# A change to a kernel

A Trainium2 kernel in raw Bass. Each change is traced through the code before it is run; then its result is given, and at the end why.

## The inputs

From the reference program:

~~~python
D_MODEL = 2048
BATCH = 1
SEQ = 256
DEPTH = 1
N_META = 16
GRID_W = 64
Q_BLOCK = 128
HEAD_DIM = 128
MIX_WIDTH = D_MODEL
A_WIDTH = MIX_WIDTH // 2
A_HEADS = A_WIDTH // HEAD_DIM
A_KV_HEADS = 2
A_GROUP = A_HEADS // A_KV_HEADS
B_WIDTH = MIX_WIDTH - A_WIDTH
B_V_DIM = HEAD_DIM
B_QK_DIM = HEAD_DIM // 2
B_HEADS = B_WIDTH // B_V_DIM
ROPE_THETA = 10000.0
NORM_EPS = 1e-6
A_Q_COLS = A_HEADS * HEAD_DIM
A_KV_COLS = A_KV_HEADS * HEAD_DIM
A_GATE_COLS = A_WIDTH
B_QK_COLS = B_HEADS * 2 * B_QK_DIM
B_V_COLS = B_HEADS * B_V_DIM
B_GATE_COLS = B_WIDTH
IN_PROJ_SIZES = (A_Q_COLS, A_KV_COLS, A_KV_COLS, A_GATE_COLS,
                 B_QK_COLS, B_QK_COLS, B_V_COLS, B_GATE_COLS)
IN_PROJ_WIDTH = sum(IN_PROJ_SIZES)
SPLIT_POINTS = tuple(int(c) for c in np.cumsum(IN_PROJ_SIZES)[:-1])
CHUNK = 64
LEFT_CHUNKS = 8
BAND = LEFT_CHUNKS + 1
N_HEADS = 16
HEAD_DIM_2 = 64
ATTN_WIDTH = N_HEADS * HEAD_DIM_2
MAX_REL = 128
POOL_WINDOWS = (2, 4, 8, 16)
EPS = 1e-6
def setup_inputs(seed=0):
    out = dict(first_inputs(seed))
    for name, value in second_inputs(seed + 1).items():
        if name != "x":
            out[name + "_2"] = value
    return out
def setup_inputs(seed=0):
    import zlib
    import numpy as np
    out = dict(_drawn_inputs(seed))
    spreads = {}
    factors = {'q_norm_g': 8.0,
     'k_norm_g': 8.0,
     'lambda_q1': 2.761,
     'lambda_k2': 8.0,
     'subln_g': 3.221,
     'post_norm_g': 3.805,
     'norm_mix_2': 7.481,
     'rel_bias_2': 30.648,
     'pool_scale_2': 8.0,
     'norm_ffn_2': 21.121,
     'norm_final_2': 7.42}
    for name, (base, spread) in spreads.items():
        noise = np.random.default_rng([zlib.crc32(name.encode()), seed]).standard_normal(out[name].shape)
        drawn = base * np.exp(spread * noise) if base else spread * noise
        out[name] = __import__('jax').numpy.asarray(drawn.astype(out[name].dtype))
    for name, factor in factors.items():
        out[name] = (out[name] * factor).astype(out[name].dtype)
    return out
~~~

## The kernel

This version passes the check below. Parts that the changes do not touch are left out, as marked.

~~~python
import numpy as np
import concourse.bass as bass
from concourse import mybir
from concourse.alu_op_type import AluOpType as ALU
F32 = mybir.dt.float32
F32R = mybir.dt.float32r
ACT = mybir.ActivationFunctionType
AX = mybir.AxisListType.X
P = 128
D = 2048
KT = D // P
TOK = 256
TT = TOK // P
# ... lines 14 to 16 left out
CW = 512
# ... lines 18 to 22 left out
SCALE_B = 0.125
# ... lines 24 to 26 left out
FF_CHUNKS = DFF // CW
# ... lines 28 to 36 left out
Q_LOOP = Q_FF + 3
LOOPS = FF_CHUNKS - 2
Q_TAIL = Q_LOOP + 3 * LOOPS
# ... lines 40 to 45 left out
U_TAIL = U_LOOP + 8 * LOOPS
# ... lines 47 to 57 left out
XT_PARTS = ((0, 2), (2, 4), (4, 8), (8, 12), (12, 16))
# ... lines 59 to 69 left out
    return 16 <= n < ITEMS1
GATE_STEPS = ((11, 6), (12, 2), (12, 3))
G_X, G_Y, G_H1, G_POOL, G_ATT, G_MERGED, G_H2, G_FF = 0, 8, 16, 24, 28, 32, 40, 48
# ... lines 73 to 81 stand in the diff
    def __init__(self, engine, sem):
        self.engine, self.sem, self.n = engine, sem, 0
    def step(self, instruction):
        instruction.then_inc(self.sem, 1)
        self.n = self.n + 1
        return self.n
    def after(self, n):
        self.engine.wait_ge(self.sem, n)
def build(nc, t, out):
    from contextlib import ExitStack
    ctx = ExitStack()
    with ctx:
        base = (nc.sbuf_base + 63) // 64 * 64
        top = [base]
        def place(name, shape, dt=F32, at=None):
            size = 4 * int(np.prod(shape[1:]))
            if at is None:
                at = top[0]
                top[0] = at + (size + 31) // 32 * 32
            return nc.alloc_sbuf_tensor_at(name, shape, dt, offset=at)
        raw = place("raw", [P, 4, 4, CW])
        whi = place("whi", [P, 4, 2, CW], F32R)
        wlo = place("wlo", [P, 4, 2, CW], F32R)
        xres = place("xres", [P, TT, D])
        o_ybuf = top[0]
        ybuf = place("ybuf", [P, TT, D])
        o_h = top[0]
        hboth = place("hboth", [P, 2, KT, TOK], F32R)
        hhi, hlo = hboth[:, 0], hboth[:, 1]
# ... lines 111 to 117 left out
        ident, gcol = start_c[:, 0:P], start_c[:, P:P + 56]
# ... lines 119 to 171 left out
        gates = place("gates", [P, KT, TOK], at=o_ybuf)
        gate_now = place("gate_now", [P, 4, TOK], at=o_stg)
        msum = place("msum", [P, 4, TOK], at=o_p)
# ... lines 175 to 180 stand in the diff
        sqj = place("sqj", [P, CW], at=o_ybuf + 8192)
        outb = place("outb", [P, TT, D], at=o_r)
        invc = place("invc", [P, 4, 16], at=o_s + 2048)
        pair = [ctx.enter_context(nc.psum_tensor(f"acc{p}", [P, TT, CW], F32)) for p in range(2)]
        acc = [[pair[p][:, i, :] for i in range(TT)] for p in range(2)]
        sbank = [ctx.enter_context(nc.psum_tensor(f"scores{i}", [P, CW], F32)) for i in range(2)]
        aux = [ctx.enter_context(nc.psum_tensor(f"aux{i}", [P, CW], F32)) for i in range(2)]
# ... lines 188 to 196 left out
        ssy = st[:, 60:68].rearrange("p (i c) -> p i c", c=4)
        rp = st[:, 68:70]
# ... lines 199 to 202 left out
        sso = st[:, 92:100].rearrange("p (i c) -> p i c", c=4)
        r4 = st[:, 100:102]
        def sem(name):
            return ctx.enter_context(nc.semaphore(name))
        raw_in = [sem(f"raw_in{u}") for u in range(4)]
        hi_ready, lo_ready, piece_used = sem("hi_ready"), sem("lo_ready"), sem("piece_used")
        stat_hi, stat_ready = sem("stat_hi"), sem("stat_ready")
        meta_scaled, meta_hi, meta_stat = sem("meta_scaled"), sem("meta_hi"), sem("meta_stat")
        rows_taken = sem("rows_taken")
        aux_ready = sem("aux_ready")
# ... lines 213 to 216 left out
        lam_in, grow_in, poolw_in, gfin_in = sem("lam_in"), sem("grow_in"), sem("poolw_in"), sem("gfin_in")
        bias2_in = sem("bias2_in")
        out_done = sem("out_done")
        squares1, var1, rstd1 = sem("squares1"), sem("var1"), sem("rstd1")
        rope_tables, zeroed, half_set, lam_sums, lam_exp, lam_ready = (
            sem("rope_tables"), sem("zeroed"), sem("half_set"), sem("lam_sums"), sem("lam_exp"), sem("lam_ready"))
        evicted = sem("evicted")
        turned = sem("turned")
        rbc_ready = sem("rbc_ready")
        scores_ready, biased, negmax, exped, probs = sem("scores_ready"), sem("biased"), sem("negmax"), sem("exped"), sem("probs")
        pt_ready, osq, ovar, attended, y_scaled = sem("pt_ready"), sem("osq"), sem("ovar"), sem("attended"), sem("y_scaled")
        alibi_ready, rope_squares, roped = sem("alibi_ready"), sem("rope_squares"), sem("roped")
        qk_taken = sem("qk_taken")
        silu_a, gated = sem("silu_a"), sem("gated")
        ysq, post_scaled, yvar, yrstd, h1_ready, h1sq, h1var, h1rstd = (
            sem("ysq"), sem("post_scaled"), sem("yvar"), sem("yrstd"), sem("h1_ready"), sem("h1sq"), sem("h1var"),
            sem("h1rstd"))
        mask_set, pooled, gate_b, merged_a, merged = (
# ... lines 235 to 246 stand in the diff
        def block_taken(b, half=1):
            return (evicted, EVICTED[b]) if b in EVICTED else (turned, TURNED[b, half])
        def use_taken(n):
            if n < U_MIX:
                blocks = [(b, h) for b in range(Q_MIX) for h in range(2) if use_of(b, h) == n]
                b, half = blocks[-1]
                if Q_WOUT <= b < Q_W2:
                    return post_scaled, b - Q_WOUT + 1
# ... lines 255 to 261 left out
        def late(pe, q, j, transpose_group, aux_bank, aux_used):
# ... lines 263 to 284 left out
        def stat_home(s):
# ... lines 286 to 300 left out
                return ahi[:, k:k + 2, :], alo[:, k:k + 2, :], None
            if s < G_H2:
                k = 2 * (s - G_MERGED)
# ... lines 304 to 313 stand in the diff
        def evict2(act, prev, banks, pieces):
            act.wait_ge(piece_used, pieces)
            if prev == 4:
                act.wait_ge(h1rstd, 1)
            for i in range(TT):
                done = nc.scalar.activation(v2[:, i, (prev - 4) * CW:(prev - 3) * CW], banks[i][:], ACT.Copy, scale=r2[:, i:i + 1])
            done.then_inc(evicted, 1)
        def sigmoid_a(act, c):
            act.wait_ge(turned, TURNED[Q_W2 + 8 + c, "scaled"])
# ... lines 323 to 326 left out
        def branch_sum(dve, c, half, k, done):
            dve.wait_ge(piece_used, 8 * (Q_MIX + 2 * c + 1) + 4 * k + 2 * half + 2)
# ... lines 329 to 336 left out
        def branch_b(dve, chain, c):
# ... lines 338 to 342 left out
            nc.vector.tensor_tensor(y, y, gate_now[:], ALU.add).then_inc(merged, 1)
        @block.tensor
        def _(pe):
            uses = [0]
            free_at = [None, None]
            def aux_bank():
                b = uses[0] % 2
                if free_at[b] is not None:
                    pe.wait_ge(*free_at[b])
                return aux[b]
            def aux_used(name, free):
# ... lines 354 to 359 stand in the diff
                    hi, lo = whi[:, slot, k, :], wlo[:, slot, k, :]
                    for i in range(TT):
                        sh, sl = stat(kt0 + k, i)
                        nc.tensor.matmul(banks[i][:], sh, hi, start=start, stop=False)
                        nc.tensor.matmul(banks[i][:], sh, lo, start=False, stop=False)
                        done = nc.tensor.matmul(banks[i][:], sl, hi, start=False, stop=stop)
                done.then_inc(piece_used, 1)
            def piece_turned(j, banks, hi_of, lo_of, first=None):
                for k in range(2):
                    kt = 2 * j + k
                    if first is not None:
                        pe.wait_ge(*first[k])
                    for c in range(4):
                        o = banks[c // 2][:, c % 2 * TOK:(c % 2 + 1) * TOK]
                        hi, lo = (w[:, j % 4, k, c * P:(c + 1) * P] for w in (whi, wlo))
                        nc.tensor.matmul(o, hi, hi_of[:, kt, 0:TOK], start=kt == 0 and c % 2 == 0, stop=False)
                        nc.tensor.matmul(o, hi, lo_of[:, kt, 0:TOK], start=False, stop=False)
                        done = nc.tensor.matmul(o, lo, hi_of[:, kt, 0:TOK], start=False, stop=kt == KT - 1 and c % 2 == 1)
                done.then_inc(piece_used, 1)
            def piece_halved(j, p):
                for k in range(4):
                    kt = 4 * (j % 4) + k
                    for c in range(2):
                        at = 256 * (k % 2) + c * P
                        hi, lo = (w[:, j % 4, k // 2, at:at + P] for w in (whi, wlo))
# ... lines 385 to 389 left out
            def piece_summed(slot, p, both, kt0, tiles=KT):
                for k in range(4):
                    kt = kt0 + k
                    for c in range(2):
                        at = 256 * (k % 2) + c * P
                        hi, lo = (w[:, slot, k // 2, at:at + P] for w in (whi, wlo))
# ... lines 396 to 436 left out
            def y_stat(kt, i):
                hi, lo = (yhi, ylo) if kt < 8 else (hhi, hlo)
# ... lines 439 to 441 left out
            def transpose_group(s, src, kt):
                bank = aux_bank()
                for k in range(2):
                    for i in range(TT):
                        done = nc.tensor.transpose(bank[:, k * TOK + i * P:k * TOK + (i + 1) * P],
                                                   src[:, i, (kt + k) * P:(kt + k + 1) * P], ident)
                done.then_inc(aux_ready, 1)
                aux_used(("stat", s), (stat_ready, s + 1))
# ... lines 450 to 583 left out
            for c in range(4):
                b = Q_WOUT + c
                for j in range(8):
# ... lines 587 to 589 left out
                            y_group(G_Y + s)
                    if c == 0:
                        pe.wait_ge(stat_ready, G_Y + j + 1)
# ... lines 593 to 606 stand in the diff
                    g = 8 * b + j
                    attention(g)
                    if c == 0 and 1 <= j < 7:
                        h1_chunk(G_H1 + j + 1)
                        transpose_group(G_H1 + j + 1, xres, 2 * (j + 1))
                    if c == 1 and j == 1:
# ... lines 613 to 619 stand in the diff
                        pe.wait_ge(*use_taken(n - 2))
                    pe.wait_ge(lo_ready, g + 1)
# ... lines 622 to 628 stand in the diff
                for half_q in range(2):
                    q = Q_MIX + 2 * c + half_q
                    for j in range(8):
                        g = 8 * q + j
                        late(pe, q, j, transpose_group, aux_bank, aux_used)
# ... lines 634 to 636 left out
                        pe.wait_ge(lo_ready, g + 1)
                        if half_q == 0:
                            piece_summed(g % 4, n % 2, hboth, 4 * (j % 4))
                        else:
                            if c == 0 and j == 0:
                                pe.wait_ge(stat_ready, G_ATT + 4)
# ... lines 643 to 672 left out
            def f_stat(buf):
                return lambda kt, i: (fhi[buf][:, kt, i * P:(i + 1) * P], flo[buf][:, kt, i * P:(i + 1) * P])
            with pe.Fori(0, LOOPS) as i:
# ... lines 676 to 691 left out
                for j in range(8):
                    if j in (0, 4):
                        pe.wait_ge(ff_up_sum, 2 * i + 3 + j // 4)
                    pe.wait_ge(lo_ready, g0 + 16 + j + 1)
                    piece_summed(j % 4, (U_LOOP + j // 4) % 2, hboth, 4 * (j % 4))
            last = FF_CHUNKS - 1
            for j in range(8):
                if j in (0, 4):
                    pe.wait_ge(ff_gate_sum, 2 * last + 1 + j // 4)
                pe.wait_ge(lo_ready, 8 * Q_TAIL + j + 1)
                piece_summed(j % 4, (U_TAIL + j // 4) % 2, hboth, 4 * (j % 4))
            for j in range(8):
                m = j // 2
                if j in (0, 2):
                    pe.wait_ge(ff_up_sum, 2 * last + 1 + m)
                if j in (4, 6):
# ... lines 708 to 721 stand in the diff
                return bass.AP(tensor=ap.tensor, offset=0, ap=[[0, P], [1, n]])
            def quad(q, srcs):
                for u in range(4):
                    sp.wait_ge(lo_ready, 8 * (q - 1) + 2 * u + 2)
                    sp.dma_start(raw[:, u], srcs[u].rearrange("(k p) n -> p k n", p=P)).then_inc(raw_in[u], 16)
            def halved_block(q, w, c0):
                for u in range(4):
                    sp.wait_ge(lo_ready, 8 * (q - 1) + 2 * u + 2)
# ... lines 730 to 732 left out
            def branch_block(q, ws, c0):
                for u in range(4):
                    sp.wait_ge(lo_ready, 8 * (q - 1) + 2 * u + 2)
# ... lines 736 to 743 left out
            first = [w.rearrange("(k p) n -> p k n", p=P) for w in column_block(w1, W1[0][2] * CW)]
            def x_part(c):
                lo, hi = XT_PARTS[c]
# ... lines 747 to 765 left out
            for q in range(1, Q_WOUT):
                c0 = W1[q][2] * CW
# ... lines 768 to 773 left out
            for c in range(12):
# ... lines 775 to 778 left out
                if c == 1:
                    sp.wait_ge(stat_ready, G_Y + 8)
                    sp.dma_start(invc[:], t["invc_t"]).then_inc(poolw_in, 16)
                    sp.dma_start(poolw[:], t["pool_w_2"][0].rearrange("g (k p) e -> p (g k) e", p=P)).then_inc(poolw_in, 16)
# ... lines 783 to 790 left out
            sp.wait_ge(merged, 4)
            sp.dma_start(gfin[:], rows(t["norm_final_2"], D)).then_inc(gfin_in, 16)
            with sp.Fori(0, LOOPS) as i:
                quad(Q_LOOP + 3 * i, row_block(wdn, i * CW))
                halved_block(Q_LOOP + 1 + 3 * i, wgu, DFF + (i + 1) * CW)
                halved_block(Q_LOOP + 2 + 3 * i, wgu, (i + 2) * CW)
# ... lines 797 to 808 stand in the diff
            def split(q, j):
                g = 8 * q + j
                if isinstance(g, int) and g == 0:
                    act.wait_ge(first_in, 16)
                    nc.scalar.activation(whi[:, 0, 0], raw[:, 0, 0], ACT.Copy).then_inc(first_hi, 1)
                    nc.scalar.activation(whi[:, 0, 1], raw[:, 0, 1], ACT.Copy).then_inc(hi_ready, 1)
                    return
                if isinstance(g, int) and g == 1:
# ... lines 817 to 822 stand in the diff
            def stat_group(s):
                hi, _, g = stat_home(s)
# ... lines 825 to 830 stand in the diff
                    for k in range(2):
                        done = nc.scalar.activation(hi[:, k, :], xt[:, 2 * s + k, :], ACT.Copy, scale=gcol[:, g + k:g + k + 1])
                    done.then_inc(stat_hi, 1)
                    return
                act.wait_ge(aux_ready, use["stat", s])
                bank = aux[(use["stat", s] - 1) % 2]
                if g is None:
                    nc.scalar.activation(hi, bank[:], ACT.Copy).then_inc(stat_hi, 1)
                else:
                    nc.scalar.activation(hi[:, 0, :], bank[:, 0:TOK], ACT.Copy, scale=gcol[:, g:g + 1])
                    nc.scalar.activation(hi[:, 1, :], bank[:, TOK:CW], ACT.Copy, scale=gcol[:, g + 1:g + 2]).then_inc(stat_hi, 1)
            def attention_early(g):
                n = item_at(g, 7, 6)
                if n is not None:
                    for i in range(2 if is_a(n) else 1):
                        act.wait_ge(aux_ready, use["pt", n, i])
# ... lines 847 to 854 left out
                if n is not None and is_b(n):
                    act.wait_ge(aux_ready, use["o", n])
                    nc.scalar.activation(junk2[:], aux[(use["o", n] - 1) % 2][:, 0:HD], ACT.Square,
                                         accum_out=sm[:, n, 4:5]).then_inc(osq, 1)
            def attention(g):
                b, a = item_at(g, 4, 3), item_at(g, 3)
                n = a if a is not None and is_a(a) else b if b is not None and not is_a(b) else None
                if n is not None:
                    act.wait_ge(negmax, n + 1)
                    for i in range(2):
                        keys = KEYS if n < ITEMS1 else P * (i + 1)
                        e = pslot(n)[:, i, 0:keys]
                        done = nc.scalar.activation(e, sbank[i][:, 0:KEYS] if is_a(n) else e, ACT.Exp,
                                                    bias=sm[:, n, i:i + 1], scale=SCALE_A if is_a(n) else 1.0,
                                                    accum_out=sm[:, n, 2 + i:3 + i])
# ... lines 870 to 877 left out
            def block1_side(b, j):
                prev = b - 1
                if j == 2 and prev in EVICTED:
# ... lines 881 to 889 left out
                    for i in range(TT):
                        done = nc.scalar.activation(dst[:, i, :], acc[use_of(prev) % 2][i][:], ACT.Silu if what == "gb" else ACT.Copy,
                                                    scale=ss[:, i:i + 1])
# ... lines 893 to 943 left out
            for b in range(Q_WOUT):
                for j in range(8):
# ... lines 946 to 961 left out
                    if b == 1 and j < 2:
                        act.wait_ge(xres_in, 16)
                        nc.scalar.activation((vb, qta)[j][:].rearrange("p a b -> p (a b)")[:, 0:D], xres[:, j, :], ACT.Square,
                                             accum_out=ss[:, j:j + 1]).then_inc(squares1, 1)
# ... lines 966 to 984 left out
            for c in range(4):
                b = Q_WOUT + c
                for j in range(8):
# ... lines 988 to 1000 left out
                    if c and j == 2:
                        y_squares(act, b - 1)
# ... lines 1003 to 1012 stand in the diff
                        stat_group(G_H1 + 7)
                    if c == 0 and j > 2:
                        stat_group(G_H1 + j - 1)
                        if j >= 4:
                            k = j - 4
                            for i in range(TT):
                                act.wait_ge(h1_ready, TT * (k + 1) + i + 1)
                                done = nc.scalar.activation(tmp[:, 0, :], xres[:, i, k * CW:(k + 1) * CW], ACT.Square,
                                                            accum_out=ssx[:, i, k:k + 1])
                                chain.after(chain.step(done)) if (i, k) != (TT - 1, 3) else done.then_inc(h1sq, 1)
                    attention(8 * b + j)
                    prev = c - 1
                    if c in (1, 2) and j == 3:
                        act.wait_ge(h1_ready, 10)
# ... lines 1027 to 1104 left out
            last = FF_CHUNKS - 1
            for j in range(8):
                split(Q_TAIL, j)
                if j == 4:
                    gate_silu(last)
            for j in range(8):
                split(Q_TAIL + 1, j)
                if j == 4:
# ... lines 1113 to 1134 stand in the diff
            def split(q, j):
                g = 8 * q + j
                if isinstance(g, int) and g == 0:
                    for k, (half_hi, half_lo) in enumerate(((first_hi, first_lo), (hi_ready, lo_ready))):
                        dve.wait_ge(half_hi, 1)
# ... lines 1140 to 1152 stand in the diff
                        done = nc.vector.scalar_tensor_tensor(lo[:, k, :], xt[:, 2 * s + k, :], gcol[:, g + k:g + k + 1],
                                                              hi[:, k, :].bitcast(F32), ALU.mult, ALU.subtract)
                    done.then_inc(stat_ready, 1)
                    return
                bank = aux[(use["stat", s] - 1) % 2]
                if g is None:
                    nc.vector.tensor_tensor(lo, bank[:], hi.bitcast(F32), ALU.subtract).then_inc(stat_ready, 1)
                else:
                    nc.vector.scalar_tensor_tensor(lo[:, 0, :], bank[:, 0:TOK], gcol[:, g:g + 1], hi[:, 0, :].bitcast(F32),
                                                   ALU.mult, ALU.subtract)
                    nc.vector.scalar_tensor_tensor(lo[:, 1, :], bank[:, TOK:CW], gcol[:, g + 1:g + 2], hi[:, 1, :].bitcast(F32),
                                                   ALU.mult, ALU.subtract).then_inc(stat_ready, 1)
# ... lines 1165 to 1300 left out
            for b in range(Q_WOUT):
                for j in range(8):
# ... lines 1303 to 1336 left out
                    if b == 1 and j == 1:
                        dve.wait_ge(squares1, 3)
                        chain.after(chain.step(nc.vector.tensor_scalar(ss[:, 0:2], ss[:, 0:2], 1.0 / D, EPS, ALU.mult, ALU.add)))
                        nc.vector.tensor_scalar(ss[0:META, 2:3], ss[0:META, 2:3], 1.0 / D, EPS, ALU.mult, ALU.add).then_inc(var1, 1)
                    if b == 2 and j == 1:
                        dve.wait_ge(lam_exp, 1)
                        chain.after(chain.step(nc.vector.tensor_tensor(lam, lsum[:, 0:1], lsum[:, 1:2], ALU.subtract)))
                        nc.vector.tensor_scalar(lam, lam, LAMBDA_INIT, None, ALU.add).then_inc(lam_ready, 1)
# ... lines 1345 to 1347 left out
            def post_scale(b):
                c = b - Q_WOUT
                if c == 0:
                    dve.wait_ge(grow_in, 16)
                    dve.wait_ge(stat_ready, G_Y + 8)
                cs = slice(c * CW, (c + 1) * CW)
# ... lines 1354 to 1362 stand in the diff
                chain.after(chain.step(nc.vector.reduce_sum(dst, src, AX)))
                nc.vector.tensor_scalar(dst, dst, 1.0 / D, EPS, ALU.mult, ALU.add).then_inc(sem_out, 1)
            for c in range(4):
                b = Q_WOUT + c
                for j in range(8):
# ... lines 1368 to 1376 left out
                    if c == 0 and j == 7:
                        stat_group(G_Y + 6)
# ... lines 1379 to 1387 stand in the diff
                h = c % 2 * 4 if c < 8 else 4 * (c - 8)
                dst, scale = ((q2t, SCALE_B), (k2t, 1.0), None, (ut, 1.0))[c // 2] if c < 8 else (gates, 1.0)
                return dst[:, h:h + 4, :], scale
            def summed2(c, j):
# ... lines 1392 to 1395 left out
                if j == 3 and Q_W2 + c - 1 in SUMMED:
                    dst, scale = home2(c - 1)
                    take_scaled(Q_W2 + c - 1, dst, rbc2[:], scale)
# ... lines 1399 to 1412 stand in the diff
                    if c == 0 and j > 2:
                        stat_group(G_H1 + j - 1)
                        if j in (3, 5):
                            h1_chunk((j + 1) // 2 * CW, (j + 3) // 2 * CW)
                    if c == 1 and j == 0:
                        stat_group(G_H1 + 7)
                    if c == 1 and j == 0:
                        total(ssx, r2, h1var, h1sq, 1)
# ... lines 1421 to 1461 left out
            def h2_add(c):
                dve.wait_ge(piece_used, 8 * (Q_WO2 + c) + 8)
                x = xres[:, :, c * CW:(c + 1) * CW]
                nc.vector.tensor_tensor(x, pair[(U_WO2 + c) % 2][:], x, ALU.add).then_inc(h2_added, 1)
            def first_gate(pieces):
                dve.wait_ge(piece_used, pieces)
# ... lines 1468 to 1470 left out
            def half_sum(dst, use, half, pieces, done):
                dve.wait_ge(piece_used, pieces)
                add_halves(dst[:, 2 * half:2 * half + 2, :], use % 2).then_inc(done, 1)
# ... lines 1474 to 1478 left out
                dve.wait_ge(ff_gate, i + 1)
                nc.vector.tensor_tensor(fprod[:], fprod[:], fgate[:], ALU.mult).then_inc(ff_up, 1)
# ... lines 1481 to 1495 stand in the diff
                    split(q, j)
                    if c == 0 and j in (0, 2):
# ... lines 1498 to 1531 left out
            with dve.Fori(0, LOOPS) as i:
# ... lines 1533 to 1542 left out
                for j in range(8):
# ... lines 1544 to 1547 left out
                    if j == 6:
                        dve.wait_ge(stat_ready, G_FF + i + 1)
                        half_sum(fprod, U_LOOP + 4, 0, 8 * q0 + 12, ff_up_sum)
                for j in range(8):
# ... lines 1552 to 1556 left out
                    if j == 5:
                        ff_stat(i + 1, 0)
                    if j == 6:
# ... lines 1560 to 1579 stand in the diff
                    half_sum(fgate, U_TAIL - 1, 1, 8 * Q_TAIL, ff_gate_sum)
                if j == 3:
                    gate_out(last)
                if j == 6:
                    dve.wait_ge(stat_ready, G_FF + last)
                    half_sum(fprod, U_TAIL, 0, 8 * Q_TAIL + 4, ff_up_sum)
            for j in range(8):
# ... lines 1587 to 1591 left out
                if j in (4, 6):
                    m = (j - 4) // 2
                    down_add(m, (U_TAIL + m) % 2, 8 * (Q_TAIL + 1) + 2 * m + 2)
                if j == 5:
                    ff_stat(last, 1)
            for j in range(8):
                split(Q_TAIL + 2, j)
# ... lines 1599 to 1618 stand in the diff
            def rsqrt(v):
                shape = v.shape[1]
                return nc.gpsimd.tensor_tensor(v, v, half[0:v.shape[0], 0:shape], ALU.pow)
# ... lines 1622 to 1645 left out
            def block1(g):
# ... lines 1647 to 1662 left out
                if b == 1:
                    if j == 0:
                        pool.wait_ge(var1, 1)
                        chain.after(chain.step(rsqrt(ss[:, 0:2])))
                        rsqrt(ss[0:META, 2:3]).then_inc(rstd1, 1)
# ... lines 1668 to 1671 left out
                        rotate(2, stgm[:, 0:256], META, 2, (6, 9))
                if b and W1[b - 1][0] == "qa" and j in (3, 4):
                    rotate(3 + 2 * (b - 8) + j - 3, stg[:, j - 3, :], P, 4, (j - 3, 2 + j - 3))
# ... lines 1675 to 1682 stand in the diff
            for w in range(4):
                pool.wait_ge(turned, TURNED[Q_W2 + 6 + w // 2, 'scaled'])
                u = ut[:, 2 * w:2 * w + 2, :]
# ... lines 1686 to 1697 left out
                s1 = chain.step(nc.gpsimd.tensor_tensor(src[:, :, 0:16], src[:, :, 0:16],
                                                        dims(invc[:, w, :], [0, 2], [1, 16]), ALU.mult))
                s2 = chain.step(nc.gpsimd.tensor_scalar(src[:, :, 16:TOK], src[:, :, 16:TOK], 1.0 / win, None, ALU.mult))
                chain.after(s2)
                nc.gpsimd.tensor_tensor(u, src, u, ALU.subtract).then_inc(pooled, 1)
            pool.wait_ge(h2var, 1)
            rsqrt(r3).then_inc(h2rstd, 1)
# ... lines 1705 to 1712 stand in the diff
    real = np.arange(TOK)
    row = np.concatenate([real // 64, np.zeros(META)]).astype(f)
    col = np.concatenate([real % 64, np.zeros(META)]).astype(f)
# ... lines 1716 to 1749 left out
~~~

## The check

Each version is built for the chip and then run in the instruction-level simulator with its race detector on. The run must end, and the outputs must be finite and agree with the reference within bounds. A version can fail by a data race, a semaphore race, a deadlock, NaN or inf, wrong values, a read of memory that it has not written, or a refusal by the build. The simulator fills memory that was never written with NaN and refuses most reads of bytes that still belong to an earlier tile.

## Change 1, to the kernel above

~~~diff
--- before.py
+++ after.py
@@ -73,9 +73,8 @@
 LATE = {26: G_POOL, 27: G_POOL + 2, 28: G_ATT, 29: G_ATT + 2}
 LATE.update({31 + 2 * c: G_MERGED + 2 * c for c in range(4)})
 LATE.update({Q_WO2 + 1 + c: G_H2 + 2 * c for c in range(4)})
-OUT_V = ((0, 0), (0, 1), (0, 2), (0, 3), (1, 0))
-OUT_S = ((1, 1), (1, 2), (1, 3))
-OUT_ORDER = (("V", 0), ("S", 0), ("V", 1), ("V", 2), ("S", 1), ("V", 3), ("V", 4), ("S", 2))
+OUT_V = ((0, 1), (0, 1))
+OUT_S = ((2, 3), (2, 3))
 def dims(ap, *free):
     return bass.AP(tensor=ap.tensor, offset=ap.offset, ap=[list(ap.ap[0])] + [list(f) for f in free])
 class Chain:
@@ -175,6 +174,8 @@
         fhi = [place(f"fhi{i}", [P, 4, TOK], F32R, at=o_r + 49152 + 8192 * i) for i in range(2)]
         flo = [place(f"flo{i}", [P, 4, TOK], F32R, at=o_r + 53248 + 8192 * i) for i in range(2)]
         gfin = place("gfin", [P, D], at=o_r + 32768)
+        late_hi = place("late_hi", [P, 4, 2, CW], F32R, at=o_h)
+        late_lo = place("late_lo", [P, 4, 2, CW], F32R, at=o_h + 16384)
         fgate = place("fgate", [P, 4, TOK], at=o_ybuf)
         fprod = place("fprod", [P, 4, TOK], at=o_ybuf + 4096)
         rbc3 = place("rbc3", [P, TOK], at=o_ybuf + 10240)
@@ -235,12 +236,14 @@
             sem("mask_set"), sem("pooled"), sem("gate_b"), sem("merged_a"), sem("merged"))
         gate_a, gate_b_out = sem("gate_a"), sem("gate_b_out")
         gate_b_sum, a_sum, b_sum = sem("gate_b_sum"), sem("a_sum"), sem("b_sum")
+        y_tile0, h1_first_hi, h1_first_lo = sem("y_tile0"), sem("h1_first_hi"), sem("h1_first_lo")
+        tile_done = sem("tile_done")
         h2_added, h2sq, h2var, h2rstd = sem("h2_added"), sem("h2sq"), sem("h2var"), sem("h2rstd")
         ff_out, ff_silu, ff_gate, ff_up = sem("ff_out"), sem("ff_silu"), sem("ff_gate"), sem("ff_up")
         ff_gate_sum, ff_up_sum = sem("ff_gate_sum"), sem("ff_up_sum")
-        down_added, half_added = sem("down_added"), sem("half_added")
+        down_added = sem("down_added")
         last_sq, last_var, last_rstd, out_ready = sem("last_sq"), sem("last_var"), sem("last_rstd"), sem("out_ready")
-        out_gained, out_last = sem("out_gained"), sem("out_last")
+        out_gained, out_act = sem("out_gained"), sem("out_act")
         dve_steps, pool_steps, act_steps = sem("dve_steps"), sem("pool_steps"), sem("act_steps")
         block = ctx.enter_context(nc.Block())
         use = {}
@@ -304,10 +307,16 @@
                 return mhi[:, k:k + 2, :], mlo[:, k:k + 2, :], None
             k = 2 * (s - G_H2)
             return hhi[:, k:k + 2, :], hlo[:, k:k + 2, :], 32 + k
-        def y_squares(act, b):
-            act.wait_ge(piece_used, 8 * b + 8)
+        last_banks = [[aux[0], aux[1], sbank[0], sbank[1]], [acc[0][0], acc[0][1], acc[1][0], acc[1][1]]]
+        def late_slot(w, late, j):
+            return late[:, j] if j < 4 else w[:, j - 4]
+        def y_squares(act, b, tiles=range(TT)):
             c = b - Q_WOUT
-            for i in range(TT):
+            for i in tiles:
+                if c == 3 and i == 0:
+                    act.wait_ge(y_tile0, 1)
+                else:
+                    act.wait_ge(piece_used, 8 * b + 8)
                 if c or i:
                     act.wait_ge(ysq, TT * c + i)
                 nc.scalar.activation(tmp[:, 0, :], acc[use_of(b) % 2][i][:], ACT.Square, accum_out=ssy[:, i, c:c + 1]).then_inc(ysq, 1)
@@ -354,6 +363,19 @@
                 free_at[uses[0] % 2] = free
                 use[name] = uses[0] + 1
                 uses[0] += 1
+            def pieces_by_tile(banks, stat, slots, kt0):
+                for i in range(TT):
+                    for n, slot in enumerate(slots):
+                        for k in range(2):
+                            hi, lo = whi[:, slot, k, :], wlo[:, slot, k, :]
+                            sh, sl = stat(kt0 + 2 * n + k, i)
+                            nc.tensor.matmul(banks[i][:], sh, hi, start=False, stop=False)
+                            nc.tensor.matmul(banks[i][:], sh, lo, start=False, stop=False)
+                            done = nc.tensor.matmul(banks[i][:], sl, hi, start=False, stop=n == len(slots) - 1 and k == 1)
+                        if i == 1:
+                            done.then_inc(piece_used, 1)
+                    if i == 0:
+                        done.then_inc(y_tile0, 1)
             def piece(slot, first, last, banks, stat, kt0):
                 for k in range(2):
                     start, stop = first and k == 0, last and k == 1
@@ -593,14 +615,29 @@
                     n = use_of(b)
                     if j == 0:
                         pe.wait_ge(*use_taken(n - 2))
+                    if c == 3 and j == 6:
+                        pe.wait_ge(lo_ready, g + 2)
+                        pieces_by_tile(acc[n % 2], y_stat, (g % 4, (g + 1) % 4), 12)
+                        break
                     pe.wait_ge(lo_ready, g + 1)
                     piece(g % 4, j == 0, j == 7, acc[n % 2], y_stat, 2 * j)
             def h1_chunk(s):
                 k = s - G_H1
-                pe.wait_ge(h1_ready, 2 * (k + 1 if k < 2 else k // 2 + 2))
-            for s in range(G_H1, G_H1 + 2):
-                h1_chunk(s)
-                transpose_group(s, xres, 2 * (s - G_H1))
+                pe.wait_ge(h1_ready, 2 * (k // 2 + 2))
+            banks = []
+            for i in range(TT):
+                for k in range(2):
+                    if i == 0:
+                        bank = aux_bank()
+                        banks.append(((bank, 0), (sbank[0], 0)) if k == 0 else ((bank, 0), (bank, TOK)))
+                        aux_used(("stat", G_H1 + k), (stat_ready, G_H1 + k + 1))
+                    pe.wait_ge(h1_ready, 2 * i + k + 1)
+                    for m in range(2):
+                        kt = 2 * k + m
+                        bank, at = banks[k][m]
+                        done = nc.tensor.transpose(bank[:, at + i * P:at + (i + 1) * P], xres[:, i, kt * P:(kt + 1) * P], ident)
+                    if i == 1:
+                        done.then_inc(aux_ready, 1)
             for c in range(12):
                 b = Q_W2 + c
                 for j in range(8):
@@ -613,7 +650,7 @@
                         pe.wait_ge(h1rstd, 1)
                         broadcast_r(r2, "rbc2")
                     late(pe, b, j, transpose_group, aux_bank, aux_used)
-                    if c == 0:
+                    if c == 0 and j:
                         pe.wait_ge(stat_ready, G_H1 + j + 1)
                     n = use_of(b, j // 4)
                     if j == 0 or j == 4 and b in SUMMED:
@@ -622,7 +659,7 @@
                     if b in SUMMED:
                         piece_summed(g % 4, n % 2, hboth, 4 * (j % 4))
                     elif c == 0:
-                        piece_turned(j, acc[n % 2], hhi, hlo)
+                        piece_turned(j, acc[n % 2], hhi, hlo, first=((h1_first_lo, 1), (stat_ready, G_H1 + 1)) if j == 0 else None)
                     else:
                         piece(g % 4, j == 0, j == 7, acc[n % 2], h_stat, 2 * j)
             for c in range(4):
@@ -708,14 +745,22 @@
                     pe.wait_ge(down_added, 4 * (last - 1) + m - 1)
                 pe.wait_ge(lo_ready, 8 * (Q_TAIL + 1) + j + 1)
                 piece(j % 4, j % 2 == 0, j % 2 == 1, acc[(U_TAIL + m) % 2], f_stat(0), 2 * (j % 2))
-            for j in range(8):
-                m = j // 2
-                if j == 0:
-                    pe.wait_ge(stat_ready, G_FF + last + 1)
-                if j % 2 == 0:
-                    pe.wait_ge(down_added, 4 * last + m - 1)
-                pe.wait_ge(lo_ready, 8 * (Q_TAIL + 2) + j + 1)
-                piece(j % 4, j % 2 == 0, j % 2 == 1, acc[(U_TAIL + m) % 2], f_stat(1), 2 * (j % 2))
+            pe.wait_ge(stat_ready, G_FF + last + 1)
+            for i in range(TT):
+                if i:
+                    pe.wait_ge(down_added, 4 * last)
+                for j in range(8):
+                    if i == 0:
+                        pe.wait_ge(lo_ready, 8 * (Q_TAIL + 2) + j + 1)
+                    o = last_banks[i][j // 2]
+                    for k in range(2):
+                        hi, lo = late_slot(whi, late_hi, j)[:, k, :], late_slot(wlo, late_lo, j)[:, k, :]
+                        sh, sl = f_stat(1)(2 * (j % 2) + k, i)
+                        nc.tensor.matmul(o[:], sh, hi, start=j % 2 == 0 and k == 0, stop=False)
+                        nc.tensor.matmul(o[:], sh, lo, start=False, stop=False)
+                        done = nc.tensor.matmul(o[:], sl, hi, start=False, stop=j % 2 == 1 and k == 1)
+                    if j % 2 == 1:
+                        done.then_inc(tile_done, 1)
         @block.sync
         def _(sp):
             def rows(ap, n):
@@ -797,12 +842,12 @@
             halved_block(Q_TAIL, wgu, DFF + 10 * CW)
             quad(Q_TAIL + 1, row_block(wdn, 9 * CW))
             quad(Q_TAIL + 2, row_block(wdn, 10 * CW))
-            for scaled, n in OUT_ORDER:
-                i, c = (OUT_V if scaled == "V" else OUT_S)[n]
-                cs = slice(c * CW, (c + 1) * CW)
-                sp.wait_ge(out_ready if scaled == "V" else out_last, n + 1)
-                sp.dma_start(out[0, i * P:(i + 1) * P, cs], outb[:, i, cs]).then_inc(out_done, 16)
-            sp.wait_ge(out_done, 16 * len(OUT_ORDER))
+            for i in range(TT):
+                for c in OUT_V[i]:
+                    cs = slice(c * CW, (c + 1) * CW)
+                    sp.wait_ge(out_ready, len(OUT_V[0]) * i + c + 1)
+                    sp.dma_start(out[0, i * P:(i + 1) * P, cs], outb[:, i, cs]).then_inc(out_done, 16)
+            sp.wait_ge(out_done, 16 * 4 * TT)
         @block.scalar
         def _(act):
             chain = Chain(act, act_steps)
@@ -817,6 +862,10 @@
                     act.wait_ge(raw_in[0], 16)
                 if j % 2 == 0:
                     act.wait_ge(raw_in[j // 2], 16 * (q + 1))
+                if isinstance(q, int) and q == Q_TAIL + 2:
+                    act.wait_ge(piece_used, 8 * (Q_TAIL + 1) + (0 if j < 4 else j + 1))
+                    nc.scalar.activation(late_slot(whi, late_hi, j), raw[:, j // 2, 2 * (j % 2):2 * (j % 2) + 2, :], ACT.Copy).then_inc(hi_ready, 1)
+                    return
                 if not isinstance(g, int) or g >= 4:
                     act.wait_ge(piece_used, g - 3)
                 nc.scalar.activation(whi[:, j % 4], raw[:, j // 2, 2 * (j % 2):2 * (j % 2) + 2, :], ACT.Copy).then_inc(hi_ready, 1)
@@ -825,6 +874,12 @@
                 if G_MERGED <= s < G_H2:
                     act.wait_ge(merged, (s - G_MERGED) // 2 + 1)
                     nc.scalar.activation(hi, gates[:, 2 * (s - G_MERGED):2 * (s - G_MERGED) + 2, :], ACT.Copy).then_inc(stat_hi, 1)
+                    return
+                if s == G_H1:
+                    act.wait_ge(aux_ready, use["stat", s])
+                    for k, bank in enumerate((aux[(use["stat", s] - 1) % 2], sbank[0])):
+                        nc.scalar.activation(hi[:, k, :], bank[:, 0:TOK], ACT.Copy,
+                                             scale=gcol[:, g + k:g + k + 1]).then_inc((h1_first_hi, stat_hi)[k], 1)
                     return
                 if s < G_Y:
                     act.wait_ge(x_in[XT_PART[s]], 16)
@@ -1003,10 +1058,11 @@
             for c in range(12):
                 b = Q_W2 + c
                 for j in range(8):
+                    if c == 0 and j == 2:
+                        y_squares(act, b - 1)
                     split(b, j)
                     attention_early(8 * b + j)
                     if c == 0 and j == 2:
-                        y_squares(act, b - 1)
                         stat_group(G_H1)
                         stat_group(G_H1 + 1)
                     if c == 1 and j == 0:
@@ -1113,22 +1169,21 @@
                     ff_stat(last, 1)
             for j in range(8):
                 split(Q_TAIL + 2, j)
-            for k in range(4):
-                for i in range(TT):
-                    if (i, k) == (0, 3):
-                        act.wait_ge(half_added, 1)
-                    else:
-                        act.wait_ge(down_added, 4 * last + k + 1)
-                    done = nc.scalar.activation(sqj[:], xres[:, i, k * CW:(k + 1) * CW], ACT.Square, accum_out=sso[:, i, k:k + 1])
-                    if (i, k) == (TT - 1, 3):
+            for i in range(TT):
+                for m in range(4):
+                    act.wait_ge(down_added, 4 * (last + 1) + 4 * i + m + 1)
+                    done = nc.scalar.activation(sqj[:], xres[:, i, m * CW:(m + 1) * CW], ACT.Square, accum_out=sso[:, i, m:m + 1])
+                    if m == 3:
                         done.then_inc(last_sq, 1)
                     else:
                         chain.after(chain.step(done))
-            act.wait_ge(last_rstd, 1)
-            act.wait_ge(out_gained, 1)
-            for i, c in OUT_S:
-                o = outb[:, i, c * CW:(c + 1) * CW]
-                nc.scalar.activation(o, o, ACT.Copy, scale=r4[:, i:i + 1]).then_inc(out_last, 1)
+                act.wait_ge(last_rstd, i + 1)
+                act.wait_ge(out_gained, 4 * i + 4)
+                for n, c in enumerate(OUT_S[i]):
+                    o = outb[:, i, c * CW:(c + 1) * CW]
+                    nc.scalar.activation(o, o, ACT.Copy, scale=r4[:, i:i + 1]).then_inc(out_act, 1)
+                    act.wait_ge(out_act, 2 * i + n + 1)
+                    act.dma_start(out[0, i * P:(i + 1) * P, c * CW:(c + 1) * CW], o).then_inc(out_done, 16)
         @block.vector
         def _(dve):
             chain = Chain(dve, dve_steps)
@@ -1140,13 +1195,24 @@
                         nc.vector.tensor_tensor(wlo[:, 0, k], raw[:, 0, k], whi[:, 0, k].bitcast(F32), ALU.subtract).then_inc(half_lo, 1)
                     return
                 dve.wait_ge(hi_ready, g + 1)
+                if isinstance(q, int) and q == Q_TAIL + 2:
+                    nc.vector.tensor_tensor(late_slot(wlo, late_lo, j), raw[:, j // 2, 2 * (j % 2):2 * (j % 2) + 2, :],
+                                            late_slot(whi, late_hi, j).bitcast(F32), ALU.subtract).then_inc(lo_ready, 1)
+                    return
                 nc.vector.tensor_tensor(wlo[:, j % 4], raw[:, j // 2, 2 * (j % 2):2 * (j % 2) + 2, :],
                                         whi[:, j % 4].bitcast(F32), ALU.subtract).then_inc(lo_ready, 1)
             def stat_group(s):
                 hi, lo, g = stat_home(s)
-                dve.wait_ge(stat_hi, s + 1)
+                if s != G_H1:
+                    dve.wait_ge(stat_hi, s + 1)
                 if G_MERGED <= s < G_H2:
                     nc.vector.tensor_tensor(lo, gates[:, 2 * (s - G_MERGED):2 * (s - G_MERGED) + 2, :], hi.bitcast(F32), ALU.subtract).then_inc(stat_ready, 1)
+                    return
+                if s == G_H1:
+                    for k, bank in enumerate((aux[(use["stat", s] - 1) % 2], sbank[0])):
+                        dve.wait_ge(*((h1_first_hi, 1), (stat_hi, s + 1))[k])
+                        nc.vector.scalar_tensor_tensor(lo[:, k, :], bank[:, 0:TOK], gcol[:, g + k:g + k + 1],
+                                                       hi[:, k, :].bitcast(F32), ALU.mult, ALU.subtract).then_inc((h1_first_lo, stat_ready)[k], 1)
                     return
                 if s < G_Y:
                     for k in range(2):
@@ -1354,9 +1420,6 @@
                 for i in range(TT):
                     dve.wait_ge(ysq, TT * c + i + 1)
                     done = nc.vector.tensor_tensor(ybuf[:, i, cs], acc[use_of(b) % 2][i][:], grow[:, cs], ALU.mult)
-                    if c == 3 and i == 0:
-                        chain.step(done)
-                        total(ssy, rp, yvar, ysq, 8)
                 done.then_inc(post_scaled, 1)
             def total(src, dst, sem_out, sq, n):
                 dve.wait_ge(sq, n)
@@ -1379,9 +1442,9 @@
                         stat_group(G_Y + 7)
                     if c and j == 2:
                         post_scale(b - 1)
-            def h1_chunk(c0, c1):
+            def h1_chunk(c0, c1, tiles=range(TT)):
                 cs = slice(c0, c1)
-                for i in range(TT):
+                for i in tiles:
                     x = xres[:, i, cs]
                     nc.vector.scalar_tensor_tensor(x, ybuf[:, i, cs], rp[:, i:i + 1], x, ALU.mult, ALU.add).then_inc(h1_ready, 1)
             def home2(c):
@@ -1399,14 +1462,18 @@
             for c in range(12):
                 b = Q_W2 + c
                 for j in range(8):
+                    if c == 0 and j == 2:
+                        dve.wait_ge(post_scaled, 3)
+                        for i in range(TT):
+                            total(ssy[:, i, :], rp[:, i:i + 1], yvar, ysq, 7 + i)
+                            dve.wait_ge(yrstd, i + 1)
+                            h1_chunk(0, CW // 2, (i,))
+                            h1_chunk(CW // 2, CW, (i,))
+                        post_scale(b - 1)
+                        dve.wait_ge(post_scaled, 4)
                     split(b, j)
                     attention_early(8 * b + j)
                     if c == 0 and j == 2:
-                        post_scale(b - 1)
-                        dve.wait_ge(post_scaled, 4)
-                        dve.wait_ge(yrstd, 1)
-                        h1_chunk(0, CW // 2)
-                        h1_chunk(CW // 2, CW)
                         stat_group(G_H1)
                         stat_group(G_H1 + 1)
                         h1_chunk(CW, 2 * CW)
@@ -1481,15 +1548,10 @@
             def ff_stat(i, buf):
                 dve.wait_ge(stat_hi, G_FF + i + 1)
                 nc.vector.tensor_tensor(flo[buf][:], fprod[:], fhi[buf][:].bitcast(F32), ALU.subtract).then_inc(stat_ready, 1)
-            def down_add(m, par, piece, final=False):
+            def down_add(m, par, piece):
                 dve.wait_ge(piece_used, piece)
-                if not final:
-                    x = xres[:, :, m * CW:(m + 1) * CW]
-                    nc.vector.tensor_tensor(x, pair[par][:], x, ALU.add).then_inc(down_added, 1)
-                    return
-                for i in range(TT):
-                    x = xres[:, i, m * CW:(m + 1) * CW]
-                    nc.vector.tensor_tensor(x, acc[par][i], x, ALU.add).then_inc((half_added, down_added)[i], 1)
+                x = xres[:, :, m * CW:(m + 1) * CW]
+                nc.vector.tensor_tensor(x, pair[par][:], x, ALU.add).then_inc(down_added, 1)
             for c in range(4):
                 q = Q_WO2 + c
                 for j in range(8):
@@ -1560,20 +1622,20 @@
                         dve.wait_ge(ff_up, i + 2)
                         half_sum(fgate, U_LOOP + 6, 0, 8 * q0 + 20, ff_gate_sum)
             last = FF_CHUNKS - 1
-            gained = [0]
-            def times_gain(m):
+            def last_add(i, m):
                 cs = slice(m * CW, (m + 1) * CW)
-                dve.wait_ge(down_added, 4 * last + m + 1)
-                if m == 0:
-                    dve.wait_ge(gfin_in, 16)
-                for i in range(TT):
-                    if (m, i) == (3, 1):
-                        total(sso, r4, last_var, last_sq, 1)
-                    done = nc.vector.tensor_tensor(outb[:, i, cs], xres[:, i, cs], gfin[:, cs], ALU.mult)
-                    if m == 3 and i == TT - 1:
-                        done.then_inc(out_gained, 1)
-                    else:
-                        gained[0] = chain.step(done)
+                dve.wait_ge(tile_done, 4 * i + m + 1)
+                x = xres[:, i, cs]
+                nc.vector.tensor_tensor(x, last_banks[i][m][:], x, ALU.add).then_inc(down_added, 1)
+                dve.wait_ge(down_added, 4 * (last + 1) + 4 * i + m + 1)
+                nc.vector.tensor_tensor(outb[:, i, cs], x, gfin[:, cs], ALU.mult).then_inc(out_gained, 1)
+            def finish_tile(i):
+                total(sso[:, i, :], r4[:, i:i + 1], last_var, last_sq, i + 1)
+                dve.wait_ge(last_rstd, i + 1)
+                dve.wait_ge(out_gained, 4 * i + 4)
+                for c in OUT_V[i]:
+                    o = outb[:, i, c * CW:(c + 1) * CW]
+                    nc.vector.tensor_scalar(o, o, r4[:, i:i + 1], None, ALU.mult).then_inc(out_ready, 1)
             for j in range(8):
                 split(Q_TAIL, j)
                 if j == 2:
@@ -1599,20 +1661,11 @@
                 if j in (0, 2):
                     m = 2 + j // 2
                     down_add(m, (U_TAIL + m) % 2, 8 * (Q_TAIL + 1) + 2 * m + 2)
-                if j in (4, 6):
-                    m = (j - 4) // 2
-                    down_add(m, (U_TAIL + m) % 2, 8 * (Q_TAIL + 2) + 2 * m + 2)
-                    times_gain(m)
-            down_add(2, U_TAIL % 2, 8 * (Q_TAIL + 2) + 6)
-            times_gain(2)
-            down_add(3, (U_TAIL + 1) % 2, 8 * (Q_TAIL + 2) + 8, final=True)
-            times_gain(3)
-            dve.wait_ge(last_rstd, 1)
-            chain.after(gained[0])
-            dve.wait_ge(out_gained, 1)
-            for i, c in OUT_V:
-                o = outb[:, i, c * CW:(c + 1) * CW]
-                nc.vector.tensor_scalar(o, o, r4[:, i:i + 1], None, ALU.mult).then_inc(out_ready, 1)
+            dve.wait_ge(gfin_in, 16)
+            for i in range(TT):
+                for m in range(4):
+                    last_add(i, m)
+                finish_tile(i)
         @block.gpsimd
         def _(pool):
             chain = Chain(pool, pool_steps)
@@ -1675,8 +1728,9 @@
             pool.wait_ge(half_set, 1)
             for g in range(8 * Q_WOUT):
                 block1(g)
-            pool.wait_ge(yvar, 1)
-            rsqrt(rp).then_inc(yrstd, 1)
+            for i in range(TT):
+                pool.wait_ge(yvar, i + 1)
+                rsqrt(rp[:, i:i + 1]).then_inc(yrstd, 1)
             pool.wait_ge(h1var, 1)
             rsqrt(r2).then_inc(h1rstd, 1)
             pool.wait_ge(poolw_in, 32)
@@ -1705,8 +1759,9 @@
             with pool.Fori(0, FF_CHUNKS) as i:
                 pool.wait_ge(ff_silu, i + 1)
                 nc.gpsimd.tensor_tensor(fgate[:], fgate[:], dims(rbc3[:], [0, 4], [1, TOK]), ALU.mult).then_inc(ff_gate, 1)
-            pool.wait_ge(last_var, 1)
-            rsqrt(r4).then_inc(last_rstd, 1)
+            for i in range(TT):
+                pool.wait_ge(last_var, i + 1)
+                rsqrt(r4[:, i:i + 1]).then_inc(last_rstd, 1)
 def tables():
     f = np.float32
     inv_freq = (np.float64(10000.0) ** (-np.arange(0, 64, 2) / 64.0)).astype(f)
~~~

### Trace

1. The hunks in order.
- The OUT tables become per-tile column pairs. `late_hi` and `late_lo` are placed at `o_h` and `o_h + 16384`.
- New semaphores are `y_tile0`, `h1_first_hi`, `h1_first_lo`, `tile_done` and `out_act`. `half_added` and `out_last` go.
- `last_banks` names aux, sbank and acc banks. `y_squares` gains a tile 0 wait. `pieces_by_tile` handles pieces 6 and 7 of the last WOUT block.
- The first two h1 transposes go tile by tile into aux and `sbank[0]`. `piece_turned` gets `first`. The last down projection runs tile by tile.
- SP and ACT share the output stores. ACT and DVE splits of `Q_TAIL + 2` use late slots. `G_H1` gets its own stat path on ACT and DVE.
- ACT moves `y_squares` ahead of the split and squares the end per tile.
- DVE moves `total` out of `post_scale`, interleaves h1 by tile, drops `final` from `down_add`, and replaces `times_gain` with `last_add` and `finish_tile`.
- Pool computes `rp` and `r4` per column.

2. `pieces_by_tile`: c = 3, j = 6, `kt0` = 12. Slot 2 takes kt 12 and 13, slot 3 takes 14 and 15. `start=False` is right, since j = 0 opened both banks. Tile 0 ends with one `y_tile0`. Tile 1 gives `piece_used` twice, each after both tiles have read that slot, so the total stays 8 per block. Its `lo_ready` of g + 2 needs split 7, which waits only for piece 3, so nothing cycles. The `break` skips the top of j = 7, whose lines 587 to 589 are left out, so nothing is concluded from them.

3. Does ACT square `acc[..][0]` while PE writes? PE is then on `acc[..][1]`, another bank, and `act.wait_ge(y_tile0, 1)` covers tile 0's last matmul. Tile 1 waits for `8 * b + 8`.

4. h1 by tile. `ysq` reaches 7 after tile 0 of c = 3 and 8 after tile 1, matching `7 + i`. `yvar` and `yrstd` count 1, 2 on DVE and Pool. `h1_ready` gives 1, 2 for tile 0 and 3, 4 for tile 1. PE waits `2 * i + k + 1`, which is 1, 2, 3, 4. Later chunks: k = 2 waits 6, met by the CW to 2 CW pair. ACT's waits 3 and 4 for k = 0 come after the tile chunks they read. `post_scaled` 3 covers `ybuf` columns 0 to 511.
Could DVE and ACT stall each other? ACT's `y_squares` precedes its split of j = 2, and DVE's `total` precedes its own; PE needs neither split to finish WOUT. No cycle.

5. `G_H1` banks. Group 0 fills `aux[b]` and `sbank[0]`, group 1 the other aux bank. `aux_ready` rises for k = 0, then k = 1, matching `use`. ACT reads aux, signals `h1_first_hi`, then reads `sbank[0]` while DVE reads aux. When DVE reads `sbank[0]`, ACT is on the other aux bank. The Trainium skill page on PSUM makes two engines in one bank and quadrant an error; these lines keep the banks apart. PE's first matmuls wait on `h1_first_lo` for kt 0 and on `stat_ready` for kt 1.

6. Late slots. `hboth` is 2 × 16 × 256 × 4 = 32768 bytes, exactly the two 16384-byte late tensors. ACT writes `late_hi`, and DVE `late_lo` behind `hi_ready`, after `piece_used` of `8 * (Q_TAIL + 1)`, when the last reader `piece_summed` of `Q_TAIL` is done. For j = 4 the slot is 0, last read by piece 4 of `Q_TAIL + 1`, and the wait is `+ 5`. That closes for j = 5 to 7 likewise.

7. Count of `down_added`. `row_block(wdn, 10 * CW)` is the last chunk, so `last` = 10 and `LOOPS` = 9. PE's bank guard for chunk 9 is `4 * (last - 1) + m - 1`: the add of m - 2 finished on a base of 36. Chunk 9 adds m = 0 to 3, two during `Q_TAIL + 1` and two at j = 0 and 2 of `Q_TAIL + 2`. The count is then 40 = `4 * last`. The removed lines agree: ACT and `times_gain` waited for `4 * last + k + 1`, 41 to 44, to read the finished columns. The loop's adds in lines 1533 to 1556 are not all printed, but a base of 44 would have left those guards satisfied before the last adds, making the passing code race. The new PE line `pe.wait_ge(down_added, 4 * last)` for tile 1's acc banks also takes 40 as chunk 9 complete.

8. `last_add(0, 0)` by hand. PE runs tile 0, pieces 0 and 1, and `tile_done` becomes 1. DVE waits for `tile_done` 1, adds, and raises `down_added` to 41. The next line on the same queue is `dve.wait_ge(down_added, 4 * (last + 1) + 4 * i + m + 1)` = 44 + 1 = 45. Who else could raise it? Every printed increment of `down_added` is in `down_add` or `last_add`, both on DVE. The remaining seven adds stand behind this wait. DVE never passes.

9. Is a count of 44 reachable beforehand? The `Q_TAIL + 2` loop now keeps only `j in (0, 2)`; the adds at j = 4 and 6 and the two after the loop are removed. Each tile add is new, and none lies before the first wait. Nothing supplies the missing four.

10. Effect elsewhere. ACT's first final square waits for 45 as well and stops. PE can finish both tiles, since 40 is reached. SP waits for `out_ready` 1, which comes only from `finish_tile(0)`. `out_done` stays at 0.

11. Remaining places. Tile 0 banks in `last_banks` are aux and sbank, tile 1's are acc, so DVE adds of tile 0 do not share a bank with PE. `out_ready` waits are 1, 2, 3, 4 from `len(OUT_V[0]) * i + c + 1`. `out_done` of 128 matches eight stores. `last_sq`, `last_var` and `last_rstd` count per tile on all sides. No data race shows up ahead of step 8.

12. The early reordering holds in the printed lines. The one certain fault, on every schedule, is the DVE waiting for 45 on a semaphore only it raises, with the value at 41. The forecast is a hang in the last projection, with SP, ACT and DVE stuck.

Verdict before the run: it deadlocks (chance of passing: 4 in 100).

### Result

The version deadlocked.

~~~text
DeadlockException: Deadlock detected!
simulate(): machine quiescent with 18 timeline(s) still parked — deadlock:
  core 0 I-10170: parked on SemWait { wait: SyncWait { sync_type: semaphore, id: 194, ant_name: Some("down_added"), wait_mode: sem_ge_imm, wait_value: Some(45), wait_reg: None }, receive_overhead_ns: 8 }
  core 0 I-12223: parked on SemWait { wait: SyncWait { sync_type: semaphore, id: 194, ant_name: Some("down_added"), wait_mode: sem_ge_imm, wait_value: Some(45), wait_reg: None }, receive_overhead_ns: 7 }
[cut]
~~~

## Trying a fix

Step 8 found this: the parked wait on `down_added` for 45 is that of `last_add(0, 0)`, with the count at 41. Step 10 has the same base in ACT's final squares. Both bases must become 40, `4 * last`, as PE already has it.

~~~diff
--- before.py
+++ after.py
@@ -1172,5 +1172,5 @@
             for i in range(TT):
                 for m in range(4):
-                    act.wait_ge(down_added, 4 * (last + 1) + 4 * i + m + 1)
+                    act.wait_ge(down_added, 4 * last + 4 * i + m + 1)
                     done = nc.scalar.activation(sqj[:], xres[:, i, m * CW:(m + 1) * CW], ACT.Square, accum_out=sso[:, i, m:m + 1])
                     if m == 3:
@@ -1628,5 +1628,5 @@
                 x = xres[:, i, cs]
                 nc.vector.tensor_tensor(x, last_banks[i][m][:], x, ALU.add).then_inc(down_added, 1)
-                dve.wait_ge(down_added, 4 * (last + 1) + 4 * i + m + 1)
+                dve.wait_ge(down_added, 4 * last + 4 * i + m + 1)
                 nc.vector.tensor_tensor(outb[:, i, cs], x, gfin[:, cs], ALU.mult).then_inc(out_gained, 1)
             def finish_tile(i):
~~~

The eight tile adds raise `down_added` from 40 to 48, and the patched waits ask for 41 to 48, each for exactly the add before it. If the base were not 40, the waits would pass early and a race on `xres` would show, but the PE guards agree on 40. The remaining risk is the tail that has not yet run: the per-tile statistics, the output scaling and the stores from two queues. Its printed counts match, so a pass is likely. Chance of passing: 88 in 100.

The patched version passed the check.

The run confirms the base of 40: the eight adds take `down_added` to 48 and all the waits are met (the patched version was not run on a chip). The patch cures the fault and gives up nothing of the change. "the waits would pass early" holds only for a base above 40; below it they would hang. "the parked wait" is one of two shown for 45. The hunks were run only together.

## Why change 1 failed

The deciding rule is that a `wait_ge` passes only once the count is at least its value, so a queue that alone raises a semaphore must not wait for more than it has already issued; this comes from the code and the message. Before the change, ACT and `times_gain` waited from the base `4 * last`. The Trainium skill's page on debugging hangs lists unsatisfiable semaphore waits as a cause of hangs, so a chip would hang too (not run).

The trace in hindsight. The forecast was right. Step 8 decided it, with step 7's base of 40. Step 9 is false in "none lies before the first wait": the add of `last_add(0, 0)` lies before it and gives 41, as step 8 says, so the missing count of four still holds. Step 7 leaned partly on loop lines that are left out and inferred the base from guards of the passing code. The pass with `4 * last` bears that base out. Step 2 left the unseen top of j = 7 open, and the patched version, which keeps the `break`, passed the simulator.

To carry over. When a change replaces the adds of the last chunk with finer ones on the same semaphore, recount its value just before the first new add and check that each wait covers the add whose result it guards and asks for no more than the adds that can be issued while it is pending, above all where the waiting queue is the only one that increments.
